# A change to a kernel

A Trainium2 kernel in raw Bass. Each change is traced through the code before it is run; then its result is given, and at the end why.

## The inputs

From the reference program:

~~~python
D_MODEL = 1024
BATCH = 1
SEQ = 256
DEPTH = 1
ATT_HEADS = 8
ATT_KV_HEADS = 2
ATT_HEAD_DIM = 64
ATT_GROUP = ATT_HEADS // ATT_KV_HEADS
WINDOW = 128
ATT_BLOCK = 128
RET_HEADS = 4
RET_KEY_DIM = 128
RET_VAL_DIM = 256
RET_CHUNK = 128
D_FF = -(-8 * D_MODEL // (3 * 256)) * 256
EPS = 1e-6
ATT_Q_W = ATT_HEADS * ATT_HEAD_DIM
ATT_KV_W = ATT_KV_HEADS * ATT_HEAD_DIM
RET_QK_W = RET_HEADS * RET_KEY_DIM
RET_V_W = RET_HEADS * RET_VAL_DIM
IN_WIDTHS = (ATT_Q_W, ATT_KV_W, ATT_KV_W, RET_QK_W, RET_QK_W, RET_V_W, RET_V_W, D_MODEL, D_MODEL)
D_IN = sum(IN_WIDTHS)
CHUNK = 64
MIX_A_WIDTH = D_MODEL // 2
MIX_B_WIDTH = D_MODEL - MIX_A_WIDTH
A_GROUPS = 8
A_GROUP_DIM = MIX_A_WIDTH // A_GROUPS
A_BLOCK = 128
B_HEADS = 8
B_HEAD_DIM = MIX_B_WIDTH // B_HEADS
B_LEFT_CHUNKS = 8
B_BAND = (B_LEFT_CHUNKS + 1) * CHUNK
REL_CLIP = 128
PEER_HEADS = 8
PEER_NKEYS = 128
PEER_EXPERTS = PEER_NKEYS * PEER_NKEYS
PEER_QDIM = 256
PEER_HALF = PEER_QDIM // 2
PEER_TOPK = 16
def setup_inputs(seed=0):
    out = dict(first_inputs(seed))
    for name, value in second_inputs(seed + 1).items():
        if name != "x":
            out[name + "_2"] = value
    return out
def setup_inputs(seed=0):
    import zlib
    import numpy as np
    out = dict(_drawn_inputs(seed))
    spreads = {}
    factors = {'norm_mix': 3.041,
     'att_sinks': 9.862,
     'ret_gn_gain': 6.869,
     'norm_ffn': 3.694,
     'ln_mix_g_2': 3.991,
     'gmlp_norm_g_2': 20.04,
     'q_norm_g_2': 8.0,
     'k_norm_g_2': 8.0,
     'rel_bias_2': 22.477,
     'ln_ffn_g_2': 64.0,
     'gmlp_b_s_2': 3.485}
    for name, (base, spread) in spreads.items():
        noise = np.random.default_rng([zlib.crc32(name.encode()), seed]).standard_normal(out[name].shape)
        drawn = base * np.exp(spread * noise) if base else spread * noise
        out[name] = __import__('jax').numpy.asarray(drawn.astype(out[name].dtype))
    for name, factor in factors.items():
        out[name] = (out[name] * factor).astype(out[name].dtype)
    return out
~~~

## The kernel

This version passes the check below. Parts that the changes do not touch are left out, as marked.

~~~python
import math
from contextlib import ExitStack
import concourse.bass as bass
from concourse import mybir
def two_block_kernel(
    nc, x, x_t, w_in, att_sinks, w_att_o, w_ret_o, w_out, norm_ffn, w_gate, w_up, w_down,
    final_norm, seam_cols, w_in_2, gmlp_norm_g_2, gmlp_ws_t, rel_bias_2,
    w_out_2, ln_ffn_g_2, peer_w_query_2, peer_keys_t, peer_uv, out,
):
    f32, f32r, u32 = mybir.dt.float32, mybir.dt.float32r, mybir.dt.uint32
    ALU, ACT, AX = mybir.AluOpType, mybir.ActivationFunctionType, mybir.AxisListType
    ds = bass.ds
    P = 128
    S, D = x.shape[1], x.shape[2]
    TB = S // P
    KD = D // P
# ... lines 17 to 27 left out
    CHUNK = 512
# ... lines 29 to 38 left out
    def numbered(*groups):
        at, first = 0, {}
        for name, count in groups:
            first[name] = at
            at += count
# ... lines 44 to 50 stand in the diff
    SPLIT = numbered(("att", 2), ("ret", 4), ("merged", 4), ("norm2", 4), ("ff", 11), ("norm3", 4))
    MM = numbered(("s_att", 6), ("ret_s", 4), ("o_att", 2), ("ret_state", 2), ("ret_o", 4),
                  ("s_band", 6), ("o_band_0", 1), ("gate", 2), ("first_s", 1), ("o_band_1", 1), ("second_s", 1),
                  ("s_1_0", 1), ("s_2_0", 1), ("s_3_0", 1), ("s_1_1", 1), ("s_0_1", 1), ("s_2_1", 1), ("s_3_1", 1))
    RS = numbered(("norm1", 1), ("ret", 1), ("norm2", 2), ("final", 2), ("band", 1), ("gate", 1), ("norm4", 2))
    NORM = numbered(("norm2", 1), ("norm3", 1), ("norm4", 1))
# ... lines 57 to 63 stand in the diff
    SCORE_JOBS = [(0, 0, 4), (0, 4, 4), (1, 0, 2), (1, 4, 2), (1, 2, 2), (1, 6, 2)]
    PAIRS = HEADS // 2
    FIRST_HEADS, LAST_HEADS = (0, 1, 4, 5), (2, 3, 6, 7)
    PROBS_AT = {(b, h0 + h): 4 * n + h * (b + 1) for n, (b, h0, hn) in enumerate(SCORE_JOBS) for h in range(hn)}
    G_RET, G_BS, G_Q, G_K, G_MIX, G_COLS = 0, 8, 16, 17, 18, 32
    SC_MIX, SC_AQ, SC_FFN, SC_FINAL, SC_IN2, SC_PEER, SC_COLS = 0, 2, 4, 6, 8, 10, 12
    SCALES = numbered(("norm1", 1), ("norm2", 2), ("final", 1), ("norm4", 2))
# ... lines 71 to 76 left out
    with ctx:
        def sb(name, shape, dt=f32):
            return ctx.enter_context(nc.sbuf_tensor(name, shape, dt))
        def sem(name):
            return ctx.enter_context(nc.semaphore(name))
        RAW, BIG, ARENA = 4 * 2048, TB * IN1 + 512, 12288
        AT_RAW = 0
        AT_BIG = AT_RAW + RAW
        AT_ARENA = AT_BIG + BIG
        AT_SPARE = AT_ARENA + ARENA
        AT_LATE = AT_SPARE + 2 * D
        AT_W = AT_LATE + 4096
        AT_EXTRA = AT_W + 8192
        AT_X = AT_EXTRA + CHUNK
        AT_HT = AT_X + TB * D
        SLAB = AT_HT + 2 * KD * S
        slab_at = nc.sbuf_base + (-nc.sbuf_base) % 32
        ctx.enter_context(nc.sbuf_tensor("slab", [P, SLAB], f32))
        def at(name, offset, shape, dt=f32):
            return nc.alloc_sbuf_tensor_at(name, shape, dt, offset=slab_at + 4 * offset)
        x_sb = at("x_sb", AT_X, [P, TB, D])
        hT = [at("hT_hi", AT_HT, [P, KD, S], f32r), at("hT_lo", AT_HT + KD * S, [P, KD, S], f32r)]
        mix_whole, norm_whole = at("mix_whole", AT_HT, [P, KD, S]), at("norm_whole", AT_HT + KD * S, [P, KD, S])
        gains_xT = sb("gains_xT", [P, G_COLS + TB * D])
        gains = gains_xT[:, 0:G_COLS]
        xn = gains_xT[:, G_COLS:G_COLS + TB * D].rearrange("p (b d) -> p b d", b=TB)
# ... lines 103 to 105 left out
        left_raw, right_raw = at("left_raw", AT_LATE, [P, 4, 2, CHUNK]), at("right_raw", AT_RAW + 4096, [P, 4, 2, CHUNK])
# ... lines 107 to 117 left out
        peer_row = at("peer_row", AT_BIG + 10240, [P, D])
# ... lines 119 to 127 left out
        ret_s = xn[:, 0, :].rearrange("p (h c i) -> p h c i", h=RH, c=TB)
        state = xn[:, 1, :].rearrange("p (h v) -> p h v", h=RH)
# ... lines 130 to 139 left out
        scales = sb("scales", [P, SC_COLS])
# ... lines 141 to 189 left out
        gemm = [ctx.enter_context(nc.psum_tensor(f"gemm{i}", [P, CHUNK], f32)) for i in range(4)]
        trb = [ctx.enter_context(nc.psum_tensor(f"trb{i}", [P, CHUNK], f32)) for i in range(2)]
# ... lines 192 to 203 left out
        left_landed, right_landed = [sem(f"left_landed{h}") for h in range(2)], [sem(f"right_landed{h}") for h in range(2)]
        query_landed = [[sem(f"query_landed{n}_{q}") for q in range(4)] for n in range(4)]
        left_filled, right_filled, query_filled = sem("left_filled"), sem("right_filled"), sem("query_filled")
        w_used = sem("w_used")
        g_filled = [sem("g_filled0"), sem("g_filled1")]
        g_free = [sem(f"g_free{i}") for i in range(4)]
        tr_hi = sem("tr_hi")
        tr_filled = sem("tr_filled")
        tr_out = [sem("tr_out0"), sem("tr_out1")]
# ... lines 213 to 216 left out
        normed = sem("normed")
# ... lines 218 to 267 left out
        def _(sp):
            def load_x(b):
                sp.dma_start(x_sb[:, b, :], x[0, b * P:(b + 1) * P, :]).then_inc(x_landed[b], 16)
            def load_xt(piece, k, n):
                cols = slice(G_COLS + k * S if k else 0, G_COLS + (k + n) * S)
                sp.dma_start(gains_xT[:, cols], x_t[:, cols]).then_inc(xt_landed[piece], 16)
# ... lines 274 to 343 left out
            sp.wait_ge(tr_filled, TR["qk_band"] + 4)
            for q in (0, 1):
                load_query(1, q)
            sp.wait_ge(tr_filled, TR["p_0"] + 2)
# ... lines 348 to 358 left out
            sp.dma_start(out[0, 0:P, :], xn[:, 0, :]).then_inc(stored, 16)
            for n in (1, 0):
# ... lines 361 to 364 left out
                sp.dma_start(out[0, P:2 * P, n * CHUNK:(n + 1) * CHUNK], xn[:, 1, n * CHUNK:(n + 1) * CHUNK]).then_inc(stored, 16)
            sp.wait_ge(stored, 16 * 3)
        @block.gpsimd
        def _(pool):
# ... lines 369 to 391 left out
            pool.wait_ge(tr_filled, TR["merged"] + 4)
# ... lines 393 to 408 left out
            for k in range(TOPK):
# ... lines 410 to 419 left out
                if k == 4:
                    pool.wait_ge(tr_filled, TR["p_1b"] + 2)
# ... lines 422 to 425 left out
                if k == 7:
                    pool.wait_ge(left_filled, TB)
# ... lines 428 to 448 left out
        def _(act):
            nc.scalar.preload_act_table(ACT.Sqrt)
            def hi(prev, par, landed_at, n=1024, quarters=range(4)):
                for q in quarters:
# ... lines 453 to 458 left out
                    nc.scalar.activation(w_split[0][:, q, 0:n], raw[:, par, q // 2, (q % 2) * n:(q % 2 + 1) * n], ACT.Copy).then_inc(hi_ready, 1)
            def hi_at(c, **kw):
                hi(c - 1, c % 2, landed(c), **kw)
            def squares(b, half, spill=None):
                cols = slice(half * CHUNK, (half + 1) * CHUNK)
                nc.scalar.activation(junk[:, 4 + 2 * b + half, :] if spill is None else spill, x_sb[:, b, cols], ACT.Square, scale=D ** -0.5,
                                     accum_out=ss[:, 2 * b + half:2 * b + half + 1]).then_inc(squared, 1)
            def scale_of(at):
                return lambda b: scales[:, at + b:at + b + 1]
# ... lines 468 to 477 left out
            def tile_out(c, par, b, dst, func=ACT.Copy, scale=1.0, width=CHUNK):
                act.wait_ge(g_filled[b], c + 1)
                nc.scalar.activation(dst, gemm[2 * par + b][:, 0:width], func, scale=scale).then_inc(g_free[2 * par + b], 1)
            def pairs_out(c, par, dst, scale):
                for b in range(TB):
                    act.wait_ge(g_filled[b], c + 1)
                    nc.scalar.activation(dst(b).rearrange("p (i g d) -> p g i d", i=PAIRS, g=2),
                                         gemm[2 * par + b][:].rearrange("p (g i d) -> p g i d", g=2, i=PAIRS), ACT.Copy,
                                         scale=scale(b)).then_inc(g_free[2 * par + b], 1)
            def chunk_out(c, par, dst, func=ACT.Copy, scale=1.0, width=CHUNK):
# ... lines 488 to 494 left out
            def tr_out_copy(n, dst, rows=P, scale=1.0, tiles=4):
                act.wait_ge(tr_filled, n + 1)
                nc.scalar.activation(dst, trb[n % 2][0:rows, :].rearrange("p (k t) -> p k t", k=tiles), ACT.Copy, scale=scale).then_inc(tr_out[n % 2], 1)
            def mm_out_copy(n, dst):
                act.wait_ge(mm_filled, n + 1)
                nc.scalar.activation(dst, mmb[n % 2][:], ACT.Copy).then_inc(mm_out[n % 2], 1)
            def hi_columns(name, jobs=range(4), dst=hT[0], gain=None):
                for n in jobs:
                    half, b = job_of(name, n)
                    t = TR[name] + n
                    act.wait_ge(tr_filled, t + 1)
                    if gain is None:
                        nc.scalar.activation(dst[:, 4 * half:4 * half + 4, b * P:(b + 1) * P],
                                             trb[t % 2][:].rearrange("p (k t) -> p k t", k=4), ACT.Copy).then_inc(tr_hi, 1)
                    else:
                        for k in range(4):
                            ins = nc.scalar.activation(dst[:, 4 * half + k, b * P:(b + 1) * P], trb[t % 2][:, k * P:(k + 1) * P], ACT.Copy,
                                                       scale=gains[:, gain + 4 * half + k:gain + 4 * half + k + 1])
                        ins.then_inc(tr_hi, 1)
            def values_whole(b):
                m = MM[f"o_band_{b}"]
                act.wait_ge(g_filled[b], C_U + 1)
                act.wait_ge(mm_filled, m + 1)
                nc.scalar.activation(mix_whole[:, 4:8, b * P:(b + 1) * P], mmb[m % 2][:].rearrange("p (k t) -> p k t", k=4), ACT.Copy).then_inc(mm_out[m % 2], 1)
            def mixed_whole(b):
# ... lines 520 to 525 stand in the diff
                act.wait_ge(squared, SQUARES["norm4"] + 2 * b + half)
                squares(b, half, late_junk[:])
            def norm_behind(name, c):
# ... lines 529 to 538 left out
            for q in range(4):
                if q < 3:
                    act.wait_ge(xt_landed[q], 16)
                for k in (2 * q, 2 * q + 1):
                    nc.scalar.activation(hT[0][:, k, :], xT[:, k, :], ACT.Copy, scale=gains[:, G_MIX + k:G_MIX + k + 1]).then_inc(xt_hi, 1)
                for k in (2 * q, 2 * q + 1):
                    act.wait_ge(first_landed[k], 16)
                    nc.scalar.activation(first_part_of(w_split[0], k), first_raw(k), ACT.Copy).then_inc(first_k_hi, 1)
# ... lines 547 to 590 left out
            for b in range(TB):
# ... lines 592 to 594 left out
                nc.scalar.activation(attT[0][:, :, b * P:(b + 1) * P], mmb[m % 2][:].rearrange("p (k t) -> p k t", k=4), ACT.Copy).then_inc(tr_hi, 1)
# ... lines 596 to 624 left out
            def ff_gate(c, par):
                for b in range(TB):
                    act.wait_ge(g_filled[b], c + 1)
                    nc.scalar.activation(ff_silu[:, par, b, :], gemm[2 * par + b][:, 0:256], ACT.Silu,
                                         scale=scales[:, SC_FFN + b:SC_FFN + b + 1]).then_inc(ff_silu_ready, 1)
            def ff_hi(f, par):
                p = (TR["ff"] + par) % 2
                act.wait_ge(tr_filled, f + (TR["ff"] + 1))
                nc.scalar.activation(ffT[0][:, ds(f * 2, 2), :].rearrange("p k t -> p (k t)"), trb[p][:], ACT.Copy).then_inc(tr_hi, 1)
# ... lines 634 to 656 left out
            for q in range(4):
                if q % 2 == 0:
                    act.wait_ge(w_landed[last % 2][q // 2], landed(last))
                nc.scalar.activation(w_split[0][:, q, CHUNK:2 * CHUNK], raw[:, last % 2, q // 2, (q % 2) * CHUNK:(q % 2 + 1) * CHUNK], ACT.Copy).then_inc(hi_ready, 1)
            def in2_hi(n, **kw):
                hi_at(C_IN2 + n, **kw)
            def squares_of(b, half, at, ready, count):
                act.wait_ge(ready, count)
# ... lines 665 to 689 left out
            def in2_out(n, func=ACT.Copy):
# ... lines 691 to 693 left out
            def key_columns(b):
                tr_out_copy(TR["qk_band"] + 2 * b + 1, kT2[:, :, b * P:(b + 1) * P], scale=gains[:, G_K:G_K + 1])
# ... lines 696 to 710 left out
            for b in range(TB):
                act.wait_ge(g_free[b], (C_IN2 + 2) // 2 + 1)
                nc.scalar.activation(xn[:, b, 0:HALF], proj2[:, b, HALF:D], ACT.Square, accum_out=ss[:, b:b + 1]).then_inc(squared, 1)
# ... lines 714 to 724 left out
            def gmlp_u(b):
                tile_out(C_IN2 + 4, 0, b, proj2[:, b, 0:HALF], ACT.Gelu_apprx_tanh, scale=scales[:, SC_IN2 + b:SC_IN2 + b + 1])
# ... lines 727 to 730 left out
            nc.scalar.preload_act_table(ACT.Gelu_apprx_tanh)
            gmlp_u(0)
            mixed_whole(0)
# ... lines 734 to 741 stand in the diff
            def half_query_out(filled, cols):
                act.wait_ge(query_filled, filled)
                nc.scalar.activation(first_row[:], gemm[2][:, cols], ACT.Copy, scale=query_scale(0)).then_inc(g_free[2], 1)
            def half_query_columns(name):
                t = TR[name]
                act.wait_ge(tr_filled, t + 1)
                nc.scalar.activation(first_t[:], trb[t % 2][:, 0:2 * P].rearrange("p (k t) -> p k t", k=2), ACT.Copy).then_inc(tr_out[t % 2], 1)
            def second_scores():
                m = MM["second_s"]
                act.wait_ge(mm_filled, m + 1)
                nc.scalar.activation(tk_work[:], mmb[m % 2][:, 0:2 * P], ACT.Copy).then_inc(mm_out[m % 2], 1)
            def queries_out(n, b):
                scaled("norm4", b + 1)
                act.wait_ge(query_filled, QUERY_FILLED[n, b])
                bank = QUERY_BANK[n, b][0]
                nc.scalar.activation(qp[:, b, :], gemm[bank][:], ACT.Copy, scale=query_scale(b)).then_inc(g_free[bank], 1)
# ... lines 758 to 765 left out
            scaled("norm4", 1)
            half_query_out(1, FIRST_COLS)
            half_query_columns("first_q")
# ... lines 769 to 779 left out
            def weigh(n, par, scaled_rows=True, exp_next=True, after={}):
                act.wait_ge(soft_ready, n + 1)
                for k in range(TOPK):
# ... lines 783 to 788 left out
                    nc.scalar.activation(wgt[par][:, k:k + 1], hid_g[par][:, k:k + 1], ACT.Copy, scale=g_soft[par][:, k:k + 1]).then_inc(wgt_done, 1)
                    act.wait_ge(wgt_done, n * TOPK + (k + 1))
                    nc.scalar.activation(diag[k % RING][:], ident[:], ACT.Copy, scale=wgt[par][:, k:k + 1]).then_inc(diag_ready, 1)
# ... lines 792 to 801 left out
            def whole(half):
                return lambda: normed_whole(half, 1)
            weigh(0, 0, scaled_rows=False, after={3: squared_half(0), 6: whole(0), 9: taken(1, 0), 11: turned(1, 0), 14: scored(1, 0)})
            weigh(1, 1, scaled_rows=False, after={5: squared_half(1), 8: whole(1), 11: taken(2, 0), 13: lambda: root_of("norm4", 1), 14: turned(2, 0)})
# ... lines 806 to 815 left out
            nc.scalar.activation(xn[:, 1, 0:CHUNK], gemm[1][:], ACT.Copy).then_inc(left_out, 1)
        @block.vector
        def _(dve):
# ... lines 819 to 828 left out
            def lo_columns(name, jobs=range(4), gain=None):
                for n in jobs:
# ... lines 831 to 833 left out
                    if gain is None:
                        V.tensor_tensor(hT[1][:, 4 * half:4 * half + 4, b * P:(b + 1) * P], trb[t % 2][:].rearrange("p (k t) -> p k t", k=4),
                                        hT[0][:, 4 * half:4 * half + 4, b * P:(b + 1) * P].bitcast(f32), ALU.subtract).then_inc(tr_out[t % 2], 1)
                    else:
# ... lines 838 to 842 left out
                        ins.then_inc(tr_out[t % 2], 1)
            def copy_out_tr(n, dst, src):
                dve.wait_ge(tr_filled, n + 1)
                V.tensor_copy(dst, src).then_inc(tr_out[n % 2], 1)
# ... lines 847 to 864 left out
            def variance(name, b):
                dve.wait_ge(squared, SQUARES[name] + (4 if b else 2 if name == "norm4" else 3))
                V.tensor_scalar(var[:, b:b + 1], ss[:, 2 * b:2 * b + 1], ss[:, 2 * b + 1:2 * b + 2], EPS, ALU.add, ALU.add).then_inc(var_ready, 1)
            def gained(b, half, row):
                cols = slice(half * CHUNK, (half + 1) * CHUNK)
                V.tensor_tensor(xn[:, b, cols], x_sb[:, b, cols], row[:, cols], ALU.mult).then_inc(normed, 1)
# ... lines 871 to 883 left out
            V.tensor_scalar(scales[:, SC_AQ:SC_AQ + TB], scales[:, SC_MIX:SC_MIX + TB], HD_SCALE, None, ALU.mult).then_inc(scale_ready, 1)
# ... lines 885 to 988 left out
            V.tensor_scalar(var[:, 0:TB * RH], mv[:, :, 1], EPS, None, ALU.add).then_inc(var_ready, 1)
# ... lines 990 to 1010 left out
            for n in range(2):
                if n == 1:
                    lo_at(14)
                for b in range(TB):
# ... lines 1015 to 1017 left out
                    V.tensor_tensor(ga, gemm[2 * n + b][:], ga, ALU.mult).then_inc(g_free[2 * n + b], 1)
            for n in range(2):
                lo_at(15 + n)
                for b in range(TB):
                    dve.wait_ge(g_filled[b], C_RET + n + 1)
                    gr = proj[:, b, GR + n * CHUNK:GR + (n + 1) * CHUNK]
                    V.tensor_tensor(gr, gemm[2 * n + b][:], gr, ALU.mult).then_inc(g_free[2 * n + b], 1)
                for b in range(TB):
                    dve.wait_ge(g_free[2 * n + b], (C_RET + n) // 2 + 1)
                    ga = proj[:, b, GA + n * CHUNK:GA + (n + 1) * CHUNK]
                    V.tensor_tensor(ga, ga, proj[:, b, GR + n * CHUNK:GR + (n + 1) * CHUNK], ALU.add).then_inc(merged_ready, 1)
# ... lines 1029 to 1067 left out
            def ff_lo(f, par):
                p = (TR["ff"] + par) % 2
                dve.wait_ge(tr_hi, f + (SPLIT["ff"] + 1))
                V.tensor_tensor(ffT[1][:, ds(f * 2, 2), :].rearrange("p k t -> p (k t)"), trb[p][:],
                                ffT[0][:, ds(f * 2, 2), :].rearrange("p k t -> p (k t)").bitcast(f32), ALU.subtract).then_inc(tr_out[p], 1)
# ... lines 1073 to 1101 left out
            def down_in(b, halves=range(2)):
                dve.wait_ge(g_filled[b], C_IN2)
                for n in halves:
                    xs = x_sb[:, b, n * CHUNK:(n + 1) * CHUNK]
                    V.tensor_tensor(xs, gemm[2 * n + b][:], xs, ALU.add).then_inc(g_free[2 * n + b], len([c for c in range(C_DOWN, C_IN2) if c % 2 == n]))
            def times_gain(b):
                dve.wait_ge(tr_filled, TR["norm3"] + 2 * b + 2)
                dve.wait_ge(squared, SQUARES["final"] + 2 * (b + 1))
                for n in range(2):
                    cols = slice(n * CHUNK, (n + 1) * CHUNK)
                    V.tensor_tensor(x_sb[:, b, cols], x_sb[:, b, cols], final_row[:, cols], ALU.mult).then_inc(final_ready, 1)
# ... lines 1113 to 1132 left out
            V.tensor_scalar(v, s2, EPS, None, ALU.add).then_inc(var_ready, 1)
            in2_lo(1, quarters=(3,))
            inverse_root(2, TB, RS["final"] + 1, dst=s2)
            V.tensor_tensor(scales[:, SC_IN2:SC_IN2 + TB], s2, first, ALU.mult).then_inc(scale_ready, 1)
# ... lines 1137 to 1143 left out
            V.tensor_scalar(var[:, 0:32], ss[:, 0:32], 1.0 / HD, EPS, ALU.mult, ALU.add).then_inc(var_ready, 1)
# ... lines 1145 to 1149 left out
            def query_band(b):
                t = TR["qk_band"] + 2 * b
                dve.wait_ge(tr_filled, t + 1)
                V.tensor_scalar(qT[:, :, b * P:(b + 1) * P], trb[t % 2][:].rearrange("p (i t) -> p i t", i=PAIRS),
                                gains[:, G_Q:G_Q + 1], HD_SCALE, ALU.mult, ALU.mult).then_inc(tr_out[t % 2], 1)
            def band_scores(jobs):
                for n in jobs:
# ... lines 1157 to 1159 left out
                    for h in range(hn):
                        ins = V.tensor_tensor_reduce(out=probs_of[b][:, h0 + h, :], in0=mmb[m % 2][:, h * w:(h + 1) * w],
                                                     in1=rel_toep[:, h0 + h, w - 1::-1] if w < 256 else rel_toep[:, h0 + h, ::-1], scale=1.0, scalar=-3.0e38,
                                                     op0=ALU.add, op1=ALU.max, accum_out=mx[:, b, h0 + h:h0 + h + 1])
# ... lines 1164 to 1177 left out
            V.tensor_scalar(var[:, 0:TB], ss[:, 0:TB], 1.0 / HALF, EPS, ALU.mult, ALU.add).then_inc(var_ready, 1)
# ... lines 1179 to 1192 left out
            def gate_out(n):
                m = MM["gate"] + n
                dve.wait_ge(mm_filled, MM["gate"] + 2)
                for b in range(TB):
                    ins = V.tensor_tensor(proj2[:, b, HALF + 4 * n * HD:HALF + 4 * (n + 1) * HD].rearrange("p (g c) -> p g c", g=4),
                                          mmb[m % 2][:].rearrange("p (g b c) -> p g b c", g=4, b=TB)[:, :, b, :],
                                          gains[:, G_BS + 4 * n:G_BS + 4 * n + 4].unsqueeze(2).to_broadcast([P, 4, HD]), ALU.add)
# ... lines 1200 to 1203 left out
            def gated(b):
                for n in range(2):
                    dve.wait_ge(mm_out[(MM["gate"] + n) % 2], (MM["gate"] + n) // 2 + 1)
                dve.wait_ge(g_free[b], (C_IN2 + 4) // 2 + 1)
# ... lines 1208 to 1219 stand in the diff
            band_scores((4, 5))
            in2_lo(4, quarters=(2,))
            band_max(1, 6)
# ... lines 1223 to 1227 left out
            band_probs(1, 0, 2)
            gate_out(0)
            gate_out(1)
# ... lines 1231 to 1237 stand in the diff
            def settled(in_loop):
                me.settle()
                if in_loop:
                    dve.sem_inc(dve_held, 1)
            def selection(n, par, scores=(), in_place=False):
                halves = [slice(a * P, (a + 1) * P) for a in range(2)]
# ... lines 1244 to 1248 left out
                def first_tops():
                    for bank, count in scores:
                        dve.wait_ge(mm_out[bank], count)
# ... lines 1252 to 1260 left out
                def second_numbers():
# ... lines 1262 to 1264 left out
                    me.put(V.tensor_tensor(cand[:].rearrange("p (i j) -> p i j", i=TOPK), tk_top[:, 0, :].unsqueeze(2).to_broadcast([P, TOPK, TOPK]),
                                           tk_top[:, 1, :].unsqueeze(1).to_broadcast([P, TOPK, TOPK]), ALU.add))
# ... lines 1267 to 1283 left out
                def experts():
# ... lines 1285 to 1287 left out
                    me.link(V.tensor_reduce(picked[:], hits[:], axis=AX.X, op=ALU.add))
                    V.scalar_tensor_tensor(out=expert[par][:], in0=picked[:, 0, :], scalar=float(NKEYS), in1=picked[:, 1, :],
                                           op0=ALU.mult, op1=ALU.add).then_inc(expert_ready, 1)
                return (first_tops, first_numbers, lambda: tops(1, tk_rest), second_numbers, first_best, first_places, second_best, second_places, experts)
            def experts_of(par, lo, hi, side=TOPK):
                r, w, c = slice(lo, hi), hi - lo, slice(0, side)
# ... lines 1294 to 1299 left out
                me.link(V.tensor_reduce(picked[:, :, r], both, axis=AX.X, op=ALU.add))
                V.scalar_tensor_tensor(out=expert[par][:, r], in0=picked[:, 0, r], scalar=float(NKEYS), in1=picked[:, 1, r],
                                       op0=ALU.mult, op1=ALU.add).then_inc(expert_ready, 1)
            first_scores = mmb[MM["first_s"] % 2][:, 0:2 * P]
            def both_halves(eight):
                values = tk_rest[:] if eight else first_scores
                halves = [slice(a * P, (a + 1) * P) for a in range(2)]
                cols = slice(8 * eight, 8 * eight + 8)
# ... lines 1308 to 1320 left out
            def first_eight():
                me.settle()
                V.scalar_tensor_tensor(out=expert[0][:, 0:1], in0=tk_ix[:, 0, 0:1], scalar=float(NKEYS), in1=tk_ix[:, 1, 0:1],
                                       op0=ALU.mult, op1=ALU.add).then_inc(expert_ready, 1)
# ... lines 1325 to 1335 left out
                V.scalar_tensor_tensor(out=expert[0][:, 1:2], in0=second[:, 3:4], scalar=second[:, 2:3], in1=second[:, 0:1],
                                       op0=ALU.mult, op1=ALU.add).then_inc(expert_ready, 1)
# ... lines 1338 to 1358 left out
            def dots(n, par, source, rows):
                for k in rows:
                    dve.wait_ge(row_landed[k % RING], n * 32 + 16 * (k // RING + 1))
                    u_row = uv_ring[k % RING][:, 0:D]
                    V.tensor_tensor_reduce(out=u_row, in0=u_row, in1=source, scale=1.0, scalar=0.0, op0=ALU.mult,
                                           op1=ALU.add, accum_out=hid[par][:, k:k + 1]).then_inc(row_dotted, 1)
# ... lines 1365 to 1378 left out
            def first_tile_out():
                dve.wait_ge(row_free, RING + ROWS)
                for n in range(2):
                    cols = slice(n * CHUNK, (n + 1) * CHUNK)
# ... lines 1383 to 1386 left out
            def last_tile_out():
# ... lines 1388 to 1395 left out
                V.scalar_tensor_tensor(out=xn[:, 1, CHUNK:D], **weighed(APART + 1)).then_inc(out_ready, 1)
# ... lines 1397 to 1416 left out
            dve.wait_ge(scale_ready, SCALES["norm4"] + 2)
# ... lines 1418 to 1437 left out
        def _(pe):
            def tr_bank(n):
                if n >= 2:
                    pe.wait_ge(tr_out[n % 2], n // 2)
# ... lines 1442 to 1446 left out
            def tr_ready(n):
                pe.wait_ge(tr_out[n % 2], n // 2 + 1)
            def mm_ready(n):
                pe.wait_ge(mm_out[n % 2], n // 2 + 1)
            def turn(n, sources, rows=P):
                bank = tr_bank(n)
                for i, src in enumerate(sources):
                    last = nc.tensor.transpose(bank[0:rows, i * P:i * P + src.shape[0]], src, ident[0:src.shape[0], 0:src.shape[0]])
                last.then_inc(tr_filled, 1)
            def three(bank, act_k, w, b, first, last):
                cols = slice(b * P, (b + 1) * P)
# ... lines 1458 to 1493 left out
            def norm_columns(name, b):
                def rows(n, half, b):
                    pe.wait_ge(normed, 4 * NORM[name] + n + 1)
# ... lines 1497 to 1626 left out
            def ff_rows_turned(i, par):
# ... lines 1628 to 1630 left out
                pe.wait_ge(tr_out[p], i + (n_ff + par) // 2)
# ... lines 1632 to 1635 left out
                last.then_inc(tr_filled, 1)
# ... lines 1637 to 1663 left out
            for b in range(TB):
                for f, q in [(f, q) for f in (9, 10) for q in range(4)] if b == 0 else [(f, q) for q in range(4) for f in (9, 10)]:
                    k, n = q // 2, q % 2
                    if b == 0:
                        pe.wait_ge(lo_ready, 4 * (C_DOWN + f) + q + 1)
                        if q == 0:
                            tr_ready(n_ff + f)
                    cols = slice((f - 9) * CHUNK, (f - 8) * CHUNK)
                    last = three(gemm[2 * n + b][:], [a[:, 2 * f + k, :] for a in ffT], [w[:, q, cols] for w in w_split], b, False, f == 10 and k == 1)
# ... lines 1673 to 1681 left out
            def turn_band(b, is_k):
# ... lines 1683 to 1685 left out
                turn(TR["qk_band"] + 2 * b + is_k, [proj2[:, b, at + i * P:at + (i + 1) * P] for i in range(PAIRS)])
            def score_band(jobs):
                for n in ((0, 1) if jobs[0] == 0 else (2, 3) if jobs[0] == 2 else ()):
                    tr_ready(TR["qk_band"] + n)
# ... lines 1690 to 1692 left out
            def turn_band_probs(jobs):
                for n in jobs:
                    b, h0, hn = SCORE_JOBS[n]
                    pe.wait_ge(probs_ready, TB + (1, 1, 2, 2, 3, 3)[n])
                    turn(P_BAND[n], [probs_of[b][:, h0 + h, kb * P:(kb + 1) * P] for h in range(hn) for kb in range(b + 1)])
            def band_values(b, pairs=range(PAIRS)):
                if 0 in pairs:
                    for n in ((0, 1), (2, 3, 4, 5))[b]:
                        tr_ready(P_BAND[n])
# ... lines 1702 to 1719 left out
                        last = nc.tensor.matmul(bank[:, g * P:(g + 1) * P], ws_t[:, 4 * n + g, :], proj2[:, :, at:at + HD], start=True, stop=True)
                    last.then_inc(mm_filled, 1)
            def mixed_columns(b):
# ... lines 1723 to 1729 stand in the diff
                    pe.wait_ge(lo_ready, 4 * C_U + q + 1)
                if q == 0:
                    pe.wait_ge(g_free[b], FREED)
                for j in ks:
                    last = three(gemm[b][:], [a[:, 2 * q + j, :] for a in hT], [w[:, q, j * CHUNK:(j + 1) * CHUNK] for w in w_split], b,
                                 q == 0 and j == 0, q == 3 and j == 1)
                if 1 in ks:
                    done(q, b, last)
            def whole_product(bank, columns, w, q, b, first, final):
                for j in range(2):
                    last = nc.tensor.matmul(bank, columns[:, 2 * q + j, b * P:(b + 1) * P], w[:, j, :], start=(q == first and j == 0), stop=(q == final and j == 1))
                return last
            def mixed_ready(q, b):
                if q == 0:
                    tr_ready(TR[f"mixed_0{b}"])
                if q == 2:
                    mm_ready(MM[f"o_band_{b}"])
            def out_part(half, q, b):
                bank, count = RESIDUAL_BANK[b, half]
# ... lines 1749 to 1767 stand in the diff
            def second_part(q):
                last = whole_product(gemm[2][:, SECOND_COLS], norm_whole, query_raw[0][q][:, :, SECOND_COLS], q, 0, 0, 3)
                if q == 3:
                    last.then_inc(query_filled, 1)
            def query_part(n, q, b):
                bank, count = QUERY_BANK[n, b]
                if b == 0:
                    pe.wait_ge(query_landed[n][q], 16)
                if (n, b) == (1, 1) and q % 2 == 0:
                    tr_ready(TR[f"norm4_{q // 2}1"])
                if q == 0:
                    pe.wait_ge(g_free[bank], count)
                last = whole_product(gemm[bank][:], norm_whole, query_raw[n][q], q, b, 0, 3)
                if q == 3:
                    last.then_inc(query_filled, 1)
            def turn_half_query(name, freed):
                pe.wait_ge(g_free[2], freed)
                turn(TR[name], [first_row[:, i * P:(i + 1) * P] for i in range(2)])
            def score_half_query(name, score, first_key):
                tr_ready(TR[name])
# ... lines 1788 to 1791 left out
            def turn_query(n, b):
                bank, count = QUERY_BANK[n, b]
                pe.wait_ge(g_free[bank], count + 1)
                turn(TR[f"q_{n}_{b}"], [qp[:, b, i * P:(i + 1) * P] for i in range(4)])
            def score_query(n, b):
                tr_ready(TR[f"q_{n}_{b}"])
# ... lines 1798 to 1802 left out
            u_part(0, 0)
            turn_band_probs((0, 1))
            u_part(1, 0)
            u_part(2, 0)
            band_values(0)
            u_part(3, 0)
            gate()
# ... lines 1810 to 1832 stand in the diff
                second_part(q)
            band_values(1)
            turn_half_query("second_q", FREED + 3)
            mixed_columns(1)
            score_half_query("second_q", "second_s", 2)
            for q in (2, 3, 0, 1):
                out_part(0, q, 1)
            def add_rows(b, i, begin=False, end=False, after={}, first=0, rows=TOPK, at=0):
                for k in range(first, first + rows):
# ... lines 1842 to 1845 left out
                    for n in range(1 if last_head and k >= APART else 2):
                        last_row = (APART - 1 if n else TOPK - 1) if last_head else TOPK - 1
                        last = nc.tensor.matmul(gemm[b + 2 * n][:], diag[k % RING][:], uv_ring[k % RING][:, D + n * CHUNK:D + (n + 1) * CHUNK],
# ... lines 1849 to 1854 left out
            def right(q):
                return lambda: out_part(1, q, 1)
            def columns_of(half):
                return lambda: norm4_columns(half, 1)
            def turned(n, b):
# ... lines 1860 to 1866 stand in the diff
            add_rows(0, 1, after={1: right(1), 3: part(2, 0, 0), 5: part(2, 1, 0), 6: columns_of(1), 7: part(2, 2, 0), 9: part(2, 3, 0),
                                  12: turned(2, 0), 14: scored(2, 0)})
            add_rows(0, 2, after={0: part(3, 0, 0), 2: part(3, 1, 0), 4: part(3, 2, 0), 6: part(3, 3, 0), 9: turned(3, 0), 11: scored(3, 0),
# ... lines 1870 to 1872 left out
            add_rows(0, 4, after={2: turned(0, 1), 4: scored(0, 1), 6: part(2, 0, 1), 8: part(2, 1, 1), 10: part(2, 2, 1), 12: part(2, 3, 1), 15: turned(2, 1)})
            add_rows(0, 5, after={1: scored(2, 1), 3: part(3, 0, 1), 5: part(3, 1, 1), 7: part(3, 2, 1), 9: part(3, 3, 1), 12: turned(3, 1), 14: scored(3, 1)})
            with pe.Fori(0, 3) as i:
                add_rows(0, i, rows=RING, at=6 * TOPK)
            add_rows(0, 0, end=True, first=RING, rows=RING, at=(PEER_HEADS - 1) * TOPK + RING)
            for bank in (1, 3):
                pe.wait_ge(g_free[bank], FREED + 5)
            nc.tensor.matmul(gemm[1][:], ident[:], x_sb[:, 1, 0:CHUNK], start=True, stop=False)
            add_rows(1, 0, begin=True, rows=RING)
            with pe.Fori(0, 2 * PEER_HEADS - 2) as i:
                add_rows(1, i, rows=RING, at=RING)
            add_rows(1, 0, end=True, first=RING, rows=RING, at=ROWS - RING)
NAMES = ["x", "x_t", "w_in", "att_sinks", "w_att_o", "w_ret_o", "w_out", "norm_ffn", "w_gate", "w_up", "w_down",
# ... lines 1886 to 1911 left out
~~~

## The check

Each version is built for the chip and then run in the instruction-level simulator with its race detector on. The run must end, and the outputs must be finite and agree with the reference within bounds. A version can fail by a data race, a semaphore race, a deadlock, NaN or inf, wrong values, a read of memory that it has not written, or a refusal by the build. The simulator fills memory that was never written with NaN and refuses most reads of bytes that still belong to an earlier tile.

## Change 1, to the kernel above

~~~diff
--- before.py
+++ after.py
@@ -44,7 +44,7 @@
         return first
     TR = numbered(("q_att", 2), ("k_att", 1), ("ret_qk", 4), ("p_att", 6),
                   ("ret", 4), ("merged", 4), ("norm2", 4), ("ff", 11), ("norm3", 4),
-                  ("qk_band", 4), ("p_0", 2), ("mixed_00", 1), ("norm4_00", 1), ("norm4_10", 1), ("first_q", 1),
+                  ("qk_band", 4), ("p_0", 2), ("mixed_00", 1), ("norm4_00", 1), ("norm4_10", 2), ("first_q", 1),
                   ("p_1a", 2), ("p_1b", 2), ("second_q", 1), ("mixed_01", 1), ("norm4_01", 1), ("q_1_0", 1), ("norm4_11", 1),
                   ("q_2_0", 1), ("q_3_0", 1), ("q_1_1", 1), ("q_0_1", 1), ("q_2_1", 1), ("q_3_1", 1))
     P_BAND = [TR["p_0"], TR["p_0"] + 1, TR["p_1a"], TR["p_1a"] + 1, TR["p_1b"], TR["p_1b"] + 1]
@@ -57,7 +57,7 @@
     HEAD_Q = CHUNK // 2
     C_U = C_IN2 + 4
     FREED = (C_IN2 + 3) // 2 + 1
-    RESIDUAL_BANK = {(0, 0): (2, FREED + 1), (0, 1): (0, FREED + 2), (1, 0): (3, FREED + 1), (1, 1): (3, FREED + 2)}
+    RESIDUAL_BANK = {(0, 0): (2, FREED + 1), (0, 1): (0, FREED + 3), (1, 0): (3, FREED + 1), (1, 1): (3, FREED + 2)}
     QUERY_BANK = {(1, 0): (1, FREED + 1), (2, 0): (1, FREED + 2), (3, 0): (3, FREED + 2), (1, 1): (1, FREED + 3), (0, 1): (3, FREED + 3),
                   (2, 1): (1, FREED + 4), (3, 1): (3, FREED + 4)}
     QUERY_FILLED = {job: n + 3 for n, job in enumerate(QUERY_BANK)}
@@ -520,6 +520,11 @@
                 tr_out_copy(TR[f"mixed_0{b}"], mix_whole[:, 0:4, b * P:(b + 1) * P])
             def normed_whole(half, b):
                 tr_out_copy(TR[f"norm4_{half}{b}"], norm_whole[:, 4 * half:4 * half + 4, b * P:(b + 1) * P])
+            def right_piece_whole(piece):
+                t = TR["norm4_10"] + piece
+                act.wait_ge(tr_filled, t + 1)
+                nc.scalar.activation(norm_whole[:, 4 + 2 * piece:6 + 2 * piece, 0:P], trb[t % 2][:, 0:2 * P].rearrange("p (k t) -> p k t", k=2),
+                                     ACT.Copy).then_inc(tr_out[t % 2], 1)
             def late_squares(b, half):
                 bank, count = RESIDUAL_BANK[b, half]
                 act.wait_ge(g_free[bank], count)
@@ -734,8 +739,9 @@
             nc.scalar.preload_act_table(ACT.Sqrt)
             late_squares(0, 0)
             normed_whole(0, 0)
+            right_piece_whole(0)
             late_squares(0, 1)
-            normed_whole(1, 0)
+            right_piece_whole(1)
             root_of("norm4", 0)
             def query_scale(b):
                 return scales[:, SC_PEER + b:SC_PEER + b + 1]
@@ -1208,12 +1214,20 @@
                 V.tensor_tensor(proj2[:, b, 0:HALF], proj2[:, b, 0:HALF], proj2[:, b, HALF:D], ALU.mult).then_inc(gated_ready, 1)
             def out2_row(b, half):
                 bank, count = RESIDUAL_BANK[b, half]
-                dve.wait_ge((left_filled, right_filled)[half], b + 1)
+                dve.wait_ge((left_filled, right_filled)[half], b + 1 + half)
                 xs = x_sb[:, b, half * CHUNK:(half + 1) * CHUNK]
                 V.scalar_tensor_tensor(out=xs, in0=xs, scalar=scales[:, SC_FINAL + b:SC_FINAL + b + 1], in1=gemm[bank][:],
                                        op0=ALU.mult, op1=ALU.add).then_inc(g_free[bank], 1)
                 dve.wait_ge(g_free[bank], count)
                 gained(b, half, peer_row)
+            def right_pieces():
+                for piece in range(2):
+                    dve.wait_ge(right_filled, piece + 1)
+                    cols = slice(CHUNK + piece * HEAD_Q, CHUNK + (piece + 1) * HEAD_Q)
+                    V.scalar_tensor_tensor(out=x_sb[:, 0, cols], in0=x_sb[:, 0, cols], scalar=scales[:, SC_FINAL:SC_FINAL + 1],
+                                           in1=gemm[0][:, piece * HEAD_Q:(piece + 1) * HEAD_Q], op0=ALU.mult, op1=ALU.add).then_inc(g_free[0], 1)
+                    dve.wait_ge(g_free[0], FREED + 2 + piece)
+                    V.tensor_tensor(xn[:, 0, cols], x_sb[:, 0, cols], peer_row[:, cols], ALU.mult).then_inc(normed, 1)
             def peer_scale(b):
                 inverse_root(b, 1, RS["norm4"] + b, dst=scales[:, SC_PEER + b:SC_PEER + b + 1], done=scale_ready)
             band_probs(0)
@@ -1231,7 +1245,7 @@
             gated(0)
             band_probs(1, 1, 2)
             out2_row(0, 0)
-            out2_row(0, 1)
+            right_pieces()
             variance("norm4", 0)
             peer_scale(0)
             dve.sem_inc(row_free, RING)
@@ -1723,7 +1737,7 @@
                 pe.wait_ge(gated_ready, b + 1)
                 turn(TR[f"mixed_0{b}"], [proj2[:, b, i * P:(i + 1) * P] for i in range(4)])
             def norm4_columns(half, b):
-                pe.wait_ge(normed, 4 * (NORM["norm4"] - 1) + 2 * b + half + 1)
+                pe.wait_ge(normed, 4 * (NORM["norm4"] - 1) + 3 * b + half + 1)
                 turn(TR[f"norm4_{half}{b}"], [xn[:, b, half * CHUNK + i * P:half * CHUNK + (i + 1) * P] for i in range(4)])
             def u_part(q, b, ks=(0, 1)):
                 if b == 0:
@@ -1749,19 +1763,35 @@
                 if q % 2 == 0:
                     pe.wait_ge((left_landed, right_landed)[half][q // 2], 16)
                 if q == 2:
-                    pe.wait_ge(g_free[bank], count - 1)
+                    pe.wait_ge(g_free[bank], FREED + 1 if half else FREED)
                 mixed_ready(q, b)
                 last = whole_product(gemm[bank][:], mix_whole, (left_raw, right_raw)[half][:, q], q, b, 2, 1)
                 if q == 1:
                     last.then_inc((left_filled, right_filled)[half], 1)
                 if b == 1 and half == 0 and q == 3:
                     last.then_inc(left_half, 1)
+            def right_piece(piece, quarters):
+                cols = slice(piece * HEAD_Q, (piece + 1) * HEAD_Q)
+                for q in quarters:
+                    if piece == 0 and q % 2 == 0:
+                        pe.wait_ge(right_landed[q // 2], 16)
+                    if piece == 0 and q == 2:
+                        pe.wait_ge(g_free[0], FREED + 1)
+                    mixed_ready(q, 0)
+                    last = whole_product(gemm[0][:, cols], mix_whole, right_raw[:, q, :, cols], q, 0, 2, 1)
+                if q == 1:
+                    last.then_inc(right_filled, 1)
+            def right_piece_columns(piece):
+                pe.wait_ge(normed, 4 * (NORM["norm4"] - 1) + 2 + piece)
+                turn(TR["norm4_10"] + piece, [xn[:, 0, CHUNK + piece * HEAD_Q + i * P:CHUNK + piece * HEAD_Q + (i + 1) * P] for i in range(2)])
             def first_part(q):
                 pe.wait_ge(query_landed[0][q], 16)
                 if q == 0:
                     pe.wait_ge(g_free[2], FREED + 1)
-                if q % 2 == 0:
-                    tr_ready(TR[f"norm4_{q // 2}0"])
+                if q == 0:
+                    tr_ready(TR["norm4_00"])
+                if q >= 2:
+                    tr_ready(TR["norm4_10"] + q - 2)
                 last = whole_product(gemm[2][:, FIRST_COLS], norm_whole, query_raw[0][q][:, :, FIRST_COLS], q, 0, 0, 3)
                 if q == 3:
                     last.then_inc(query_filled, 1)
@@ -1810,23 +1840,23 @@
             for q in (2, 3):
                 out_part(0, q, 0)
             mixed_columns(0)
-            for q in (2, 3):
-                out_part(1, q, 0)
+            right_piece(0, (2, 3))
             for q in (0, 1):
                 out_part(0, q, 0)
-            out_part(1, 0, 0)
+            right_piece(0, (0, 1))
             norm4_columns(0, 0)
-            out_part(1, 1, 0)
-            u_part(0, 1)
-            norm4_columns(1, 0)
-            for q in range(4):
+            right_piece(1, (2, 3, 0, 1))
+            right_piece_columns(0)
+            first_part(0)
+            right_piece_columns(1)
+            for q in range(1, 4):
                 first_part(q)
-            u_part(1, 1, (0,))
+            u_part(0, 1, (0,))
             turn_half_query("first_q", FREED + 2)
-            u_part(1, 1, (1,))
+            u_part(0, 1, (1,))
             pe.wait_ge(keys_landed, 16)
             score_half_query("first_q", "first_s", 0)
-            for q in (2, 3):
+            for q in range(1, 4):
                 u_part(q, 1)
             turn_band_probs((2, 3, 4, 5))
             for q in range(4):
@@ -1860,7 +1890,7 @@
                 return lambda: turn_query(n, b)
             def scored(n, b):
                 return lambda: score_query(n, b)
-            pe.wait_ge(g_free[0], FREED + 2)
+            pe.wait_ge(g_free[0], FREED + 3)
             pe.wait_ge(g_free[2], FREED + 3)
             add_rows(0, 0, begin=True, after={1: part(1, 0, 0), 3: part(1, 1, 0), 4: columns_of(0), 5: part(1, 2, 0), 7: part(1, 3, 0), 9: right(2),
                                               10: turned(1, 0), 12: scored(1, 0), 13: right(3), 15: right(0)})
~~~

### Trace

1. Hunks in order.
 - TR: "norm4_10" takes two numbers, so every later turn moves by one and changes trb bank.
 - RESIDUAL_BANK (0,1) becomes (0, FREED + 3).
 - ACT gains `right_piece_whole`, which copies 256 columns of a trb bank into norm_whole.
 - ACT's call order around `late_squares(0, 1)` changes.
 - DVE: `out2_row` waits `b + 1 + half`. New `right_pieces` reads gemm[0] in two 256-column halves and writes x_sb and xn, touching right_filled, g_free[0] and normed.
 - DVE calls `right_pieces()` in place of `out2_row(0, 1)`.
 - PE: `norm4_columns` uses `3 * b`; `out_part` uses literal waits; `right_piece` and `right_piece_columns` are new; `first_part` waits per turn.
 - PE's main order is rearranged and its wait on g_free[0] becomes FREED + 3.

2. Turn numbers. Summing the groups: qk_band starts at 40, p_0 at 44, mixed_00 is 46, norm4_00 47, norm4_10 48 and 49, first_q 50, p_1a 51. PE issues mixed_columns(0), norm4_columns(0, 0), the two piece turns, then first_q and p_1, in that same order. The banks are 0, 1, 0, 1, 0. Turn 49 takes bank 1 when `tr_out[1]` reaches 24, which is the copy of 47. Each piece turn has one copy with one `tr_out` increment on `t % 2`. The later counts come from names, so the parity shift carries through.

3. Does g_free[0] still add up? `gmlp_u(0)` brings bank 0 to FREED + 1. The pieces raise it to FREED + 2 and FREED + 3, and the DVE waits are `FREED + 2 + piece`. ACT's late_squares(0, 1) waits FREED + 3, and PE's add_rows entry waits FREED + 3. In `out_part`, half 0 previously waited count - 1 = FREED on banks 2 and 3; the left-hand (1, 0) has count FREED + 1, hence FREED. Half 1 for b = 1 has FREED + 2 - 1 = FREED + 1. The literals agree.

4. Counts of normed. The base is 4. DVE adds 1 for (0,0), 2 and 3 for the pieces, 4 for (0,1) of the second tile's left half, and 5 for its right half. `3 * b + half + 1` gives 1, 4 and 5; the piece turns wait for 2 and 3. All match. right_filled is 1 and 2 for the pieces and 3 for the second tile, and `out2_row(1, 1)` asks 1 + 1 + 1 = 3. Whether an omitted SP or Pool line waits on right_filled cannot be read here.

5. Could the new order lock up? ACT needs turn 47, then 48, then g_free[0] at FREED + 3, then 49. PE issues all of piece 1 before turn 48, so DVE's second piece does not depend on ACT reaching it. PE's first_part(0) needs only the copy of 47, which ACT makes before blocking on 48. Turn 49 waits on normed from DVE alone and on the copy of 47. No cycle.

6. Operands. norm_whole lies at AT_HT + KD * S, the bytes of hT_lo. Pieces write columns 0:P of rows 4 to 7, while the delayed u_part(q, 1) reads columns P:2P. They are disjoint. u_part(0, 1, (0,)) starts the group at j = 0 and `done` comes with j = 1, so the group is intact. Row 4 + 2 * piece pairs with q = 2 + piece in `first_part`, whose wait is `TR["norm4_10"] + q - 2`; correct.

7. Now bank 0 itself. A gemm tensor is [P, 512] fp32, 2 KiB, one bank. Piece 0 is gemm[0][:, 0:256], piece 1 gemm[0][:, 256:512]: the same bank and all four quadrants. Piece 1's first matmul, q = 2, j = 0, has start=True and clears written bits over the whole bank. Does that hurt piece 0? Its group closed at q = 1 earlier, and the bits are cleared, not the data. Values survive.

8. Does PE write piece 1 while DVE reads piece 0? PE order: right_piece(0, (0, 1)) raises right_filled to 1; norm4_columns(0, 0); right_piece(1, (2, 3, 0, 1)). In `right_piece` both the landed wait and the g_free[0] wait sit under `if piece == 0`. For piece 1 only `mixed_ready` remains, for turn 46 and o_band_0, both already met by piece 0.
 The gate just before is normed >= 5, raised by `gained(0, 0, ...)` at the end of out2_row(0, 0). DVE's next call is right_pieces: `dve.wait_ge(right_filled, 1)`, already satisfiable, then the scalar_tensor_tensor with `in1=gemm[0][:, 0:256]`. So the same DVE increment releases PE and precedes the DVE read.

9. Is anything else able to order them? Turn 47's bank wait is `tr_out[1] >= 23`, the copy of turn 45, older than all this. The increment of g_free[0] to FREED + 2, which marks the end of the read, is awaited by DVE itself and by nothing on PE before piece 1. PE's next DVE wait, normed >= 6 in right_piece_columns(0), follows the eight piece-1 matmuls. Thus eight 256-column matmuls write bank 0 while DVE may be reading 256 columns of it, with only four transposes between the release and the first write.

10. The columns are disjoint, so is it harmless? The Trainium skill's PSUM page says a TensorE write and a VectorE read in one bank and quadrant collide even at disjoint columns, raise PSUM_COLLISION and mostly give the reader wrong data; guarding goes by bank and quadrant, not address. By contrast, the existing split of bank 2 into FIRST_COLS and SECOND_COLS has `turn_half_query("first_q", FREED + 2)`, which waits for ACT's read before second_part writes. Bank 0's new split has no such wait.

11. The rest closes: counters, turn parity, aliasing and accumulation groups agree, and no NaN source appears in the printed lines. The leading fault is the unordered access to gemm[0] by PE's piece 1 and DVE's piece-0 read, present on every schedule as a missing order and likely to overlap in time. The forecast is a PSUM bank conflict; the remaining doubt is whether the detector counts disjoint columns.

Verdict before the run: it fails with a data race (chance of passing: 19 in 100).

### Result

The version failed with a data race.

~~~text
PsumBankConflict: PSUM bank conflict (core 0): DVE READ(gemm0) and the earlier PE WRITE(gemm0) both use PSUM bank 0, partitions 0-31, and nothing orders them: the earlier instruction is PE instruction #2145 and engine DVE is only synchronized with PE instructions through #2133.
Prior Instruction I-6566 :  PE Matmult out=[dt.float32@gemm0_set+256:[[512, 128], [1, 256]]] in=[dt.float32@right_raw_57_set+1792:[[4096, 128], [1, 256]], dt.float32@mix_whole_52_set+768:[[2048, 128], [1, 128]]] start_tensor_calc=False stop_tensor_calc=True tile_size=(128, 128) tile_position=(0, 0)  update:S[right_filled]++1
Current Instruction I-3666 : DVE TensorScalarPtr wait:S[right_filled]>=1 out=[dt.float32@x_sb_49_set+512:[[2048, 128], [1, 256]]] in=[dt.float32@x_sb_49_set+512:[[2048, 128], [1, 256]], dt.float32@scales_set+6:[[12, 128], [1, 1]], dt.float32@gemm0_set:[[512, 128], [1, 256]]] op0=AluOpType.mult reverse0=False op1=AluOpType.add reverse1=False apply_transpose=False is_tensor_scalar_addr=False is_scalar_tensor_tensor=True is_tensor_tensor_scan=False negate_second_output=False  update:S[g_free0]++1
~~~

## Trying a fix

Steps 8 and 9 found it: PE #2145 is piece 1's last matmul into gemm0+256, while DVE's gemm0 read knows PE only through #2133. Piece 1 needs its own wait for DVE's release at FREED + 2; the `piece == 0` guard denies it one.

~~~diff
--- before.py
+++ after.py
@@ -1776,6 +1776,6 @@
                     if piece == 0 and q % 2 == 0:
                         pe.wait_ge(right_landed[q // 2], 16)
-                    if piece == 0 and q == 2:
-                        pe.wait_ge(g_free[0], FREED + 1)
+                    if q == 2:
+                        pe.wait_ge(g_free[0], FREED + 1 + piece)
                     mixed_ready(q, 0)
                     last = whole_product(gemm[0][:, cols], mix_whole, right_raw[:, q, :, cols], q, 0, 2, 1)
~~~

Piece 1 starts at q = 2, so its first write now follows DVE's read of piece 0. That read needs only right_filled at 1, raised earlier by PE, so no cycle forms; the counts stay unchanged. Bank 0's next use already waits for FREED + 3. The remaining risk is a left-out line that waits for right_filled at 2, now reached before the second tile, or one that fixes a turn's bank. Chance of passing: 77 in 100.

The patched version passed the check.

The pass confirms that piece 1's wait for DVE's piece-0 read cures the fault; the patched version was not run on a chip. It gives up overlap of piece 1's matmuls with that read, and keeps the split and the early turn; a separate bank, if one is free then, could keep that overlap too. The forecast's "needs only right_filled at 1" is too narrow: in DVE's order the read also follows `out2_row(0, 0)`, which waits for `left_filled`. PE has already waited in `norm4_columns(0, 0)` for the `normed` that this call raises, so the new wait still forms no cycle.

## Why change 1 failed

The deciding rule, from the message and the Trainium skill's PSUM page, is that accesses of two engines must be ordered by bank and quadrant, not by address. Before the change, one `out2_row(0, 1)` read the whole right half after its last matmul, and the next writes to bank 0 waited for that read. On a chip, overlap would raise PSUM_COLLISION and mostly corrupt the read; whether the two overlap there was not tried.

The trace in hindsight. The forecast was right, by the real cause. Steps 8 and 9 decided it, and step 10 supplied the rule.

Step 5 is false in "needs only the copy of 47": `first_part(0)` also waits for `query_landed[0][0]` and for `g_free[2]` at FREED + 1.



The result settles step 11's doubt: disjoint columns count. Step 4 left unseen SP or Pool waits on `right_filled` open; the patched version still raises it once per piece and passed. No second fault showed.

To carry over. When one PSUM tile's read is split into column pieces that are filled in turn, check that the TensorE write of the next piece and the other engine's read of the previous one are ordered, one way or the other, whenever both pieces share a bank and quadrant.
